# A change to a kernel

A Trainium2 kernel in raw Bass. Each change is traced through the code before it is run; then its result is given, and at the end why.

## The inputs

From the reference program:

~~~python
D_MODEL = 2048
BATCH = 1
SEQ = 512
DEPTH = 1
N_META = 16
SB_HEADS = 8
SB_HEAD_DIM = D_MODEL // 16
SB_WIDTH = SB_HEADS * SB_HEAD_DIM
POOL_WINDOWS = (2, 4, 8, 16)
POOL_GROUPS = len(POOL_WINDOWS)
POOL_WIDTH = D_MODEL // 2
POOL_GROUP_DIM = POOL_WIDTH // POOL_GROUPS
Q_BLOCK = 128
RMS_EPS = 1e-6
IN_SIZES = (SB_WIDTH, SB_WIDTH, SB_WIDTH, SB_WIDTH, POOL_WIDTH, POOL_WIDTH, D_MODEL, D_MODEL)
IN_COLS = sum(IN_SIZES)
DEPTH_2 = 2
MIX_WIDTH = D_MODEL
EPS = 1e-6
BLOCK = 128
NEG = -1e30
SWA_WIDTH = MIX_WIDTH // 2
SWA_HEAD_DIM = 64
SWA_Q_HEADS = SWA_WIDTH // SWA_HEAD_DIM
SWA_KV_HEADS = 2
SWA_GROUP = SWA_Q_HEADS // SWA_KV_HEADS
WINDOW = 128
MLA_WIDTH = MIX_WIDTH - SWA_WIDTH
MLA_V_DIM = 128
MLA_HEADS = MLA_WIDTH // MLA_V_DIM
MLA_NOPE_DIM = 128
MLA_ROPE_DIM = 64
MLA_QK_DIM = MLA_NOPE_DIM + MLA_ROPE_DIM
Q_LORA_RANK = 384
KV_LORA_RANK = 256
ROPE_THETA = 10000.0
A_Q = SWA_Q_HEADS * SWA_HEAD_DIM
A_KV = SWA_KV_HEADS * SWA_HEAD_DIM
A_GATE = SWA_WIDTH
def setup_inputs(seed=0):
    out = dict(first_inputs(seed))
    for name, value in second_inputs(seed + 1).items():
        if name != "x":
            out[name + "_2"] = value
    return out
def setup_inputs(seed=0):
    import zlib
    import numpy as np
    out = dict(_drawn_inputs(seed))
    spreads = {}
    factors = {'meta_tokens': 2.995,
     'norm_gain': 5.166,
     'attn_norm_g_2': 7.321,
     'swa_sinks_2': 29.784,
     'q_a_norm_g_2': 8.0,
     'kv_a_norm_g_2': 8.0,
     'final_norm_g_2': 8.096}
    for name, (base, spread) in spreads.items():
        noise = np.random.default_rng([zlib.crc32(name.encode()), seed]).standard_normal(out[name].shape)
        drawn = base * np.exp(spread * noise) if base else spread * noise
        out[name] = __import__('jax').numpy.asarray(drawn.astype(out[name].dtype))
    for name, factor in factors.items():
        out[name] = (out[name] * factor).astype(out[name].dtype)
    return out
~~~

## The kernel

This version passes the check below. Parts that the changes do not touch are left out, as marked.

~~~python
from contextlib import ExitStack
import numpy as np
import concourse.bass as bass
from concourse import mybir
F32 = mybir.dt.float32
F32R = mybir.dt.float32r
ALU = mybir.AluOpType
ACT = mybir.ActivationFunctionType
AX_X = mybir.AxisListType.X
ds = bass.ds
P = 128
D = 2048
KT = D // P
T = 512
# ... lines 15 to 25 left out
SWA_HEADS, SWA_D = 16, 64
PAIRS = SWA_HEADS // 2
MLA_HEADS, NOPE, ROPE = 8, 128, 64
QKD = NOPE + ROPE
# ... lines 30 to 33 left out
SWA_SCALE = SWA_D ** -0.5
# ... lines 35 to 59 left out
        self.sem = ctx.enter_context(nc.semaphore(name))
# ... lines 61 to 63 left out
def constants():
# ... lines 65 to 77 left out
    inv = np.float32(10000.0) ** (-np.arange(0, ROPE, 2, dtype=np.float32) / np.float32(ROPE))
# ... lines 79 to 83 left out
def build(nc, A, out):
    with ExitStack() as ctx:
        def sig(name, per=1):
            return Signal(nc, ctx, name, per)
        def wait(eng, s, rnd, n=None):
# ... lines 89 to 94 left out
        class Area:
            def __init__(self, start, stop):
                self.start, self.at, self.stop = start, start, stop
            def take(self, name, shape, dt=F32):
                size = 4 * int(np.prod(shape[1:]))
                assert self.at + size <= self.stop, (name, self.at + size - self.stop)
                t = nc.alloc_sbuf_tensor_at(name, shape, dt, offset=self.at)
                self.at += (size + 31) // 32 * 32
                return t
            def again(self):
                return Area(self.start, self.stop)
            def rest(self):
                return Area(self.at, self.stop)
# ... lines 108 to 114 left out
        first_only = Area(whole.at, whole.at + 4 * T)
        whole.at = first_only.stop
# ... lines 117 to 135 left out
        a_area = Area(whole.at, whole.at + 2 * 4 * KT * L)
# ... lines 137 to 144 left out
        a_spare = a2.rest()
# ... lines 146 to 149 left out
        t0n = t0.rest()
# ... lines 151 to 155 left out
        t1h = t1.rest()
# ... lines 157 to 168 left out
        t1m = t1.rest()
        th = t1m.take("th", [P, 2, T])
        ytmp = t1m.take("ytmp", [P, T])
        t1p = t1.rest()
        p_hi, p_lo = t1p.take("p_hi", [P, 2, T], F32R), t1p.take("p_lo", [P, 2, T], F32R)
        u_sb = t1p.take("u_sb", [P, L])
        win = t1p.take("win", [P, 2, L])
        gs = t1p.take("gs", [P, 2, T])
        t2 = t_area.again()
        X = t2.take("X", [P, KT, T])
        nat = t2.rest().take("nat", [P, 2, TB, T])
        m2 = m_area.again()
        sq = m2.take("sq", [P, 2, T])
        acc = m2.take("acc", [P, 2, T])
# ... lines 183 to 196 stand in the diff
        t4 = t_area.again()
        c_hi, c_lo = t4.take("c_hi", [P, 3, T], F32R), t4.take("c_lo", [P, 3, T], F32R)
# ... lines 199 to 205 stand in the diff
        Pm = t4h.rest().take("Pm", [P, MLAC])
        t4w = t4h.rest()
        rope_sw = t4w.take("rope_sw", [P, T])
        rope_a = t4w.take("rope_a", [P, T])
        v_t = t4h.rest().take("v_t", [P, T])
        t4h.at += 4 * MLAC
        mv_hi, mv_lo = t4h.take("mv_hi", [P, T], F32R), t4h.take("mv_lo", [P, T], F32R)
        qn_lo = t4h.take("qn_lo", [P, T], F32R)
        qn_hi = a_spare.take("qn_hi", [P, T], F32R)
        t4l = t4.rest()
        kr_sw, kr_rot = t4l.take("kr_sw", [P, T]), t4l.take("kr_rot", [P, T])
# ... lines 217 to 223 stand in the diff
        att = ctx.enter_context(nc.psum_tensor("att", [P, 4, T], F32))
        att_flat = att[:].rearrange("p a b -> p (a b)")
        z_ps = [att_flat[:, 0:CHUNKS[0][1]], att_flat[:, 2 * T:2 * T + CHUNKS[1][1] - CHUNKS[1][0]]]
        w_loaded = [sig(f"w_loaded{s}", 16) for s in range(2)]
        w_hi_done = [sig(f"w_hi_done{s}") for s in range(2)]
        w_lo_done = [sig(f"w_lo_done{s}") for s in range(2)]
        slab_done = [sig(f"slab_done{s}") for s in range(2)]
        evacuated = [sig(f"evacuated{s}") for s in range(2)]
        const_loaded = sig("const_loaded", 16)
        cleared = sig("cleared")
        const_ready = sig("const_ready")
        vectors_turned, vectors_ready = sig("vectors_turned"), sig("vectors_ready")
# ... lines 236 to 271 left out
        pads_cleared = sig("pads_cleared", 2)
        table_loaded = sig("table_loaded", 32)
        ka_full, qa_full, ga_silu, gb_silu = (sig(n) for n in ("ka_full", "qa_full", "ga_silu", "gb_silu"))
        ka_hi_done, va_turned, va_hi_done, va_ready = (
            sig(n) for n in ("ka_hi_done", "va_turned", "va_hi_done", "va_ready"))
# ... lines 277 to 280 left out
        qa_hi_done, sw_scores = sig("qa_hi_done"), sig("sw_scores")
# ... lines 282 to 290 left out
        qr_hi_done, qr_ready = sig("qr_hi_done"), sig("qr_ready")
        mv_turned, mv_hi_done, mv_ready = sig("mv_turned"), sig("mv_hi_done"), sig("mv_ready")
        ml_scores, ml_max, ml_shift, ml_exp = sig("ml_scores"), sig("ml_max", 4), sig("ml_shift"), sig("ml_exp", 4)
        ml_inv, ml_probs, ml_turned = sig("ml_inv"), sig("ml_probs", 4), sig("ml_turned")
        pt_hi_done, pt_ready = sig("pt_hi_done", 2), sig("pt_ready", 2)
# ... lines 296 to 301 left out
        def plain(ap):
            return ap.bitcast(F32)
# ... lines 304 to 313 left out
        def split_hi(act, half, slot, n=KT, also=None):
# ... lines 315 to 319 left out
            act.activation(w_hi[slot][:, 0:int(n * P)], raw[slot][:, 0:int(n * P)], ACT.Copy).then_inc(
                w_hi_done[slot].sem, 1)
        def split_lo(dve, half, slot, n=KT):
            wait(dve, w_hi_done[slot], half)
            dve.tensor_tensor(w_lo[slot][:, 0:int(n * P)], raw[slot][:, 0:int(n * P)],
                              plain(w_hi[slot][:, 0:int(n * P)]), ALU.subtract).then_inc(w_lo_done[slot].sem, 1)
        def three(pe, out_ap, w_h, w_l, x_h, x_l, start, stop, **kw):
            pe.matmul(out_ap, w_h, x_h, start=start, stop=False, **kw)
            pe.matmul(out_ap, w_h, x_l, start=False, stop=False, **kw)
            return pe.matmul(out_ap, w_l, x_h, start=False, stop=stop, **kw)
        def slab_waits(pe, half, slot):
            wait(pe, w_lo_done[slot], half)
            if not (isinstance(half, int) and half == 0):
                wait(pe, evacuated[slot], half, 0)
        def weights(slot, i):
            return w_hi[slot][:, i * P:(i + 1) * P], w_lo[slot][:, i * P:(i + 1) * P]
        def product(pe, half, slot, hi, lo, nk=KT, wide=False, before=None, dst=None):
            slab_waits(pe, half, slot)
            for k in range(nk):
# ... lines 339 to 341 left out
                if wide:
                    for c in range(2):
                        cols = slice(c * (L // 2), (c + 1) * (L // 2))
                        last = three(pe, acc_ps[:, 2 * slot + c, 0:L // 2], wh, wl, hi[:, k, cols], lo[:, k, cols],
                                     k == 0, k == nk - 1)
                else:
                    last = three(pe, acc_ps[:, 2 * slot, :] if dst is None else dst, wh, wl, hi[:, k, :], lo[:, k, :],
# ... lines 349 to 400 left out
        def pool_first_block(pool):
# ... lines 402 to 417 left out
            pool.memset(plain(k_hi[:, L:LP]), 0.0).then_inc(cleared.sem, 1)
            pool.memset(plain(k_lo[:, L:LP]), 0.0).then_inc(cleared.sem, 1)
# ... lines 420 to 450 left out
        def pe_first_block(pe):
# ... lines 452 to 473 left out
            def scores(h):
                wait(pe, evacuated[0], H_HEADS + 2 * h)
                wait(pe, evacuated[1], H_HEADS + 2 * h)
                for b in range(KB):
                    bank = (0, 1, 2, 2, 2)[b]
                    c0 = (0, 0, 0, NQ[2], NQ[2] + NQ[3])[b]
                    keys = slice(b * P, (b + 1) * P)
                    three(pe, att[:, bank, c0:c0 + NQ[b]], k_hi[:, keys], k_lo[:, keys], q_hi[:, OFF[b]:T],
# ... lines 482 to 502 left out
            def weigh(h):
                wait(pe, a_ready, h)
                wait(pe, V_ready, h)
                for b in range(KB):
                    keys = slice(b * P, (b + 1) * P)
                    c = slice(COL[b], COL[b] + NQ[b])
                    last = three(pe, att[:, 3, OFF[b]:T], V_hi[:, keys], V_lo[:, keys], sp_hi[:, c], sp_lo[:, c],
                                 b == 0, b == KB - 1)
                last.then_inc(o_summed.sem, 1)
            def turn_v(h, first):
                wait(pe, evacuated[0], H_HEADS + 2 * h + 1)
# ... lines 514 to 560 left out
            for g in range(len(WINDOWS)):
                for j in range(5):
# ... lines 563 to 568 left out
                    else:
                        slab_waits(pe, half, slot)
                        wait(pe, p_ready, g)
                        for d in range(2):
                            for c in range(2):
                                wh, wl = weights(slot, 2 * c + d)
                                last = three(pe, acc_ps[:, 2 * slot + d, :], wh, wl, p_hi[:, c, :], p_lo[:, c, :],
# ... lines 576 to 590 left out
        def act_hn(act, stat, columns, gain, last_half):
            wait(act, slab_done[0], last_half)
            wait(act, slab_done[1], last_half)
            for f in range(KT):
                act.activation(a_hi[:, f, :], X[:, f, :], ACT.Copy, scale=gain[:, f:f + 1]).then_inc(hn_hi.sem, 1)
                if f == KT // 2:
                    act_std(act, stat, columns)
        def act_first_block(act):
            wait(act, vectors_ready, 0)
            for f in range(KT):
                wait(act, x_copied, 0, f + 1)
                act.activation(a1_hi[:, f, :], X1[:, f, :], ACT.Copy, scale=gain1[:, f:f + 1]).then_inc(hn_hi.sem, 1)
# ... lines 603 to 607 left out
                if f == 3:
                    act.wait_ge(const_loaded.sem, 16 * N_CONST)
                    act.activation(mask_sb[:], raw[1][:, 0:P], ACT.Copy).then_inc(const_ready.sem, 1)
                    act.activation(mask_causal[:], raw[1][:, P:2 * P], ACT.Copy).then_inc(const_ready.sem, 1)
                    act.activation(later_r[:], raw[1][:, 2 * P:3 * P], ACT.Copy).then_inc(const_ready.sem, 1)
                    act.activation(ident_r[:], ident[:], ACT.Copy).then_inc(const_ready.sem, 1)
                    act.activation(allneg_r[:], ones[:], ACT.Copy, scale=-1.0).then_inc(const_ready.sem, 1)
            split_hi(act, 0, 1)
            act_std(act, 0, 5)
            def softplus(h):
# ... lines 618 to 626 left out
                for c, (lo, hi) in enumerate(CHUNKS):
                    wait(act, z_sp, h, c + 1)
                    act.activation(sp_hi[:, lo:hi], E[:, lo:hi], ACT.Copy).then_inc(sp_hi_done.sem, 1)
            def exponent(h):
# ... lines 631 to 633 left out
                for c, (lo, hi) in enumerate(CHUNKS):
                    wait(act, a_exp, h, c + 1)
                    act.activation(sp_hi[:, lo:hi], E[:, lo:hi], ACT.Copy).then_inc(a_hi_done.sem, 1)
            def gate_and_v(h):
# ... lines 638 to 640 left out
                act.activation(V_hi[:, 0:T], att[:, 3, :], ACT.Copy).then_inc(V_hi_done.sem, 1)
                act.activation(V_hi[:, T:LP], acc_ps[:, 3, 0:P], ACT.Copy).then_inc(V_hi_done.sem, 1)
            def o_part(h):
                wait(act, o_gated, h)
                act.activation(tile_at(O_hi, h), otmp[:], ACT.Copy).then_inc(O_hi_done.sem, 1)
            def head(h, first):
# ... lines 647 to 654 left out
                act.activation(q_hi[:], full1[:, 0:T], ACT.Copy).then_inc(q_hi_done.sem, 1)
# ... lines 656 to 659 left out
                act.activation(k_hi[:, 0:L], full1[:], ACT.Copy).then_inc(k_hi_done.sem, 1)
# ... lines 661 to 667 left out
            def m_gate(i, h0, slot):
                wait(act, m_full[slot], (KT // 2 if h0 == H_MERGE_P else 0) + i)
                act.activation(th[:, slot, :], th[:, slot, :], ACT.Tanh, scale=0.5).then_inc(
                    evacuated[slot].sem, 1)
# ... lines 672 to 686 left out
            def pooled_out(g):
                for d in range(2):
                    wait(act, po_gated, g, d + 1)
                    act.activation(O_hi[:, 2 * g + d, :], win[:, d, 0:T], ACT.Copy).then_inc(PO_hi_done.sem, 1)
# ... lines 691 to 693 left out
            for g in range(len(WINDOWS)):
                for j in range(5):
# ... lines 696 to 699 left out
                    if j in (1, 2):
                        c = j - 1
                        wait(act, p_full, g, c + 1)
                        act.activation(p_hi[:, c, :], win[:, POOLED[g], 0:T], ACT.Copy).then_inc(p_hi_done.sem, 1)
# ... lines 704 to 714 left out
        def act_operand(act, rnd, src, scale, last_half, next_half):
            wait(act, slab_done[1], last_half)
            for f in range(KT):
                wait(act, m_merged, KT * rnd, f + 1)
                act.activation(a_hi[:, f, :], src[:, f, :], ACT.Copy, scale=scale).then_inc(op_hi.sem, 1)
                if f == KT // 2:
                    split_hi(act, next_half, 1)
        def act_out(act, rnd, h0, second, ends=False):
            def squares(f, half, slot):
                wait(act, evacuated[slot], half)
# ... lines 725 to 755 left out
        def dve_lo(dve, out, full, hi, sem):
            dve.tensor_tensor(out, full, plain(hi), ALU.subtract).then_inc(sem, 1)
        def dve_hn(dve, n, f, x, gain, hi, lo):
            wait(dve, hn_hi, n, f + 1)
            dve.scalar_tensor_tensor(lo[:, f, :], x[:, f, :], gain[:, f:f + 1], plain(hi[:, f, :]), ALU.mult,
                                     ALU.subtract).then_inc(hn_lo.sem, 1)
# ... lines 762 to 765 left out
        def dve_first_block(dve):
# ... lines 767 to 793 left out
            def softplus(h):
                wait(dve, z_ready, h)
                for c, (lo, hi) in enumerate(CHUNKS):
                    wait(dve, z_steps, h, c + 5)
                    dve.scalar_tensor_tensor(LS[:, lo:hi], z_ps[c], 0.0, E[:, lo:hi], ALU.min,
                                                           ALU.subtract).then_inc(z_low.sem, 1)
# ... lines 800 to 802 left out
                for c, (lo, hi) in enumerate(CHUNKS):
                    wait(dve, sp_hi_done, h, c + 1)
                    dve_lo(dve, sp_lo[:, lo:hi], E[:, lo:hi], sp_hi[:, lo:hi], sp_ready.sem)
            def exponent(h):
# ... lines 807 to 810 left out
                for c, (lo, hi) in enumerate(CHUNKS):
                    wait(dve, a_hi_done, h, c + 1)
                    dve_lo(dve, sp_lo[:, lo:hi], E[:, lo:hi], sp_hi[:, lo:hi], a_ready.sem)
            def gate_and_v(h):
# ... lines 815 to 817 left out
                dve.scalar_tensor_tensor(gate[:], otmp[:], 1.0, gate[:], ALU.add, ALU.mult).then_inc(
                    evacuated[1].sem, 1)
                wait(dve, V_hi_done, h, 1)
                dve_lo(dve, V_lo[:, 0:T], att[:, 3, :], V_hi[:, 0:T], V_ready.sem)
                wait(dve, V_hi_done, h, 2)
                dve_lo(dve, V_lo[:, T:LP], acc_ps[:, 3, 0:P], V_hi[:, T:LP], V_ready.sem)
            def o_part(h):
                wait(dve, o_summed, h)
                wait(dve, evacuated[1], H_HEADS + 2 * h + 1)
# ... lines 827 to 829 left out
                dve_lo(dve, tile_at(O_lo, h), otmp[:], tile_at(O_hi, h), O_ready.sem)
            def head(h, first):
# ... lines 832 to 839 left out
                dve_lo(dve, q_lo[:], full1[:, 0:T], q_hi[:], evacuated[0].sem)
# ... lines 841 to 844 left out
                wait(dve, evacuated[0], H_HEADS + 2 * h)
                dve.tensor_tensor(wide_sb(full1[:]), wide_ps(1), wide_sb(rb1[:]), ALU.mult).then_inc(k_full.sem, 1)
                wait(dve, k_hi_done, h)
                dve_lo(dve, k_lo[:, 0:L], full1[:], k_hi[:, 0:L], evacuated[1].sem)
# ... lines 849 to 852 left out
                dve.tensor_tensor(wide_sb(vT[:, 0:L]), wide_ps(0), wide_sb(rb1[:]), ALU.mult).then_inc(
                    evacuated[0].sem, 1)
# ... lines 855 to 858 left out
            def merged(i, s, h0, again):
                f = 2 * i + s
                wait(dve, slab_done[s], h0 + 2 * i + 1)
                wait(dve, evacuated[s], h0 + 2 * i)
# ... lines 863 to 865 left out
                dve.scalar_tensor_tensor(dst, th[:, s, :], 1.0, acc_ps[:, 2 * s, :], ALU.add, ALU.mult).then_inc(
                    evacuated[s].sem, 1)
                if again:
                    wait(dve, evacuated[s], h0 + 2 * i + 1)
# ... lines 870 to 891 left out
            def pooled_out(g):
                n = 5 * g + 4
                half, slot = H_POOL + n // 2, n % 2
                wait(dve, evacuated[(n - 1) % 2], H_POOL + (n - 1) // 2)
# ... lines 896 to 901 left out
                dve.tensor_tensor(O_lo[:, 2 * g:2 * g + 2, :], win[:, :, 0:T], plain(O_hi[:, 2 * g:2 * g + 2, :]),
                                  ALU.subtract).then_inc(evacuated[slot].sem, 1)
# ... lines 904 to 907 left out
            for g, w in enumerate(WINDOWS):
                for j in range(5):
# ... lines 910 to 916 left out
                    if j in (1, 2):
# ... lines 918 to 921 left out
                        dve.tensor_tensor(wide_sb(u_sb[:]), wide_ps(slot), wide_sb(rb1[:]), ALU.mult).then_inc(
                            evacuated[slot].sem, 1)
                        wait(dve, evacuated[slot], half)
                        if c == 1:
                            wait(dve, p_ready, g, 1)
                        elif g > 0:
                            last = 5 * g - 1
                            wait(dve, evacuated[last % 2], H_POOL + last // 2)
# ... lines 930 to 937 left out
                        dve.scalar_tensor_tensor(win[:, b, 0:T], src[:, META:L], 1.0 / w, u_sb[:, META:L], ALU.mult,
                                                 ALU.subtract).then_inc(p_full.sem, 1)
                        wait(dve, p_hi_done, g, c + 1)
                        dve_lo(dve, p_lo[:, c, :], win[:, b, 0:T], p_hi[:, c, :], p_ready.sem)
                    if j in (3, 4):
# ... lines 943 to 946 left out
                        dve.scalar_tensor_tensor(gs[:, j - 3, :], win[:, j - 3, 0:T], 1.0, gs[:, j - 3, :],
                                                 ALU.add, ALU.mult).then_inc(evacuated[slot].sem, 1)
# ... lines 949 to 977 left out
        def dve_operand(dve, rnd, src, scale, next_half):
            for f in range(KT):
                wait(dve, op_hi, rnd, f + 1)
                dve.scalar_tensor_tensor(a_lo[:, f, :], src[:, f, :], scale, plain(a_hi[:, f, :]), ALU.mult,
                                         ALU.subtract).then_inc(op_lo.sem, 1)
                if f == KT // 2:
                    split_lo(dve, next_half, 1)
        def dve_out(dve, rnd, h0, second, ends=False):
            def add(f, half, slot):
                wait(dve, slab_done[slot], half)
                src = att[:, 3, :] if isinstance(f, int) and f == 0 and rnd > 1 else acc_ps[:, 2 * slot, :]
                dve.tensor_tensor(tile_at(X, f), src, tile_at(X, f), ALU.add).then_inc(
                    evacuated[slot].sem, 1)
# ... lines 991 to 1041 left out
        def head_ps(hb):
            return att_flat[:, 2 * T * hb:2 * T * hb + 2 * T]
        def sp_second_block(sp):
            for l in range(DEPTH):
# ... lines 1046 to 1050 left out
                with sp.Fori(1, PAIRS + 1) as p:
                    for s in range(2):
# ... lines 1053 to 1055 left out
                        for g in range(2):
                            sp.dma_start(
                                raw[s][:].rearrange("p (k g c) -> p k g c", g=2, c=SWA_D)[:, :, g, :],
                                paired[s][:, :, g, ds(p * SWA_D - SWA_D, SWA_D)]).then_inc(
                                    (w_loaded[s], pair_loaded[s])[g].sem, 16)
                for j, c0 in enumerate((CQ0, CQ0 + P, CQ0 + 2 * P, CKV0, CKV0 + P, KR0 - ROPE)):
# ... lines 1062 to 1074 left out
                by_pair = wo[0:SWA_HEADS * SWA_D].rearrange("(g k q) n -> g q k n", g=2, k=PAIRS)
                rest = wo[SWA_HEADS * SWA_D:D].rearrange("(k p) n -> p k n", p=P)
                with sp.Fori(1, KT // 2 + 1) as i:
                    half = h0 + L_OUT - 1 + i
                    for s in range(2):
# ... lines 1080 to 1082 left out
                        for g in range(2):
                            sp.dma_start(raw[s][g * SWA_D:(g + 1) * SWA_D, 0:PAIRS * P].rearrange(
                                "q (k n) -> q k n", n=P), by_pair[g][:, :, c]).then_inc(out_rows_loaded[s].sem, 16)
                        sp.dma_start(raw[s][:, PAIRS * P:KT * P].rearrange("p (k n) -> p k n", n=P),
                                     rest[:, :, c]).then_inc(w_loaded[s].sem, 16)
        def pool_second_block(pool):
            for l in range(DEPTH):
                h0 = H_L[l]
                for c in range(4):
                    if l == 0:
                        wait(pool, x_rescaled, 0, 4 * c + 4)
                    elif c == 0:
                        wait(pool, evacuated[1], h0 - 1)
                    pool.dma_start(residual_t[:, 4 * c:4 * c + 4, :], X[:, 4 * c:4 * c + 4, :]).then_inc(
                        x_saved[c].sem, 16)
                if l > 0:
                    wait(pool, qr_turned, MLA_HEADS * l - 1)
                pool.dma_start(table[:], const["distance"]).then_inc(table_loaded.sem, 16)
# ... lines 1101 to 1107 stand in the diff
                wait(pool, slab_done[1], h0 + L_OUT - 1)
                for c in range(4):
                    if c == 2:
                        wait(pool, ml_scores, MLA_HEADS * l + MLA_HEADS - 1)
                    pool.dma_start(X[:, 4 * c:4 * c + 4, :], residual_t[:, 4 * c:4 * c + 4, :]).then_inc(
                        x_back[c].sem, 16)
        def pe_second_block(pe):
            for l in range(DEPTH):
                h0 = H_L[l]
                def h_tile(k):
                    wait(pe, hn_lo, 1 + l, k + 1)
                    if k == 4:
# ... lines 1120 to 1130 left out
                def sw_turn(p):
                    for hb in range(2):
                        wait(pe, sw_probs, PAIRS * l + p, hb + 1)
                        for b, k in SW_BLOCKS:
                            c = 2 * T * hb + sw_col(b, k)
                            last = pe.transpose(att_flat[:, c:c + P], S[:, hb, b, (k - b + 1) * P:(k - b + 2) * P],
                                                ident[:])
                        last.then_inc(sw_turned.sem, 1)
                def sw_weigh(p):
                    wait(pe, pa_ready, PAIRS * l + p)
                    for hb in range(2):
                        for k in range(TB):
                            n = min(2 * P, T - k * P)
                            c = slice(2 * P * k, 2 * P * k + n)
                            last = three(pe, acc_ps[:, 1 + 2 * hb, k * P:k * P + n], kblock(va_hi, k),
                                         kblock(va_lo, k), pa_hi[:, hb, c], pa_lo[:, hb, c], k == 0, k == TB - 1,
                                         skip_group_check=True)
                    last.then_inc(sw_summed.sem, 1)
                def sw_score(p):
                    wait(pe, evacuated[0], h0 + L_SWA + p)
                    for hb in range(2):
# ... lines 1152 to 1159 stand in the diff
                    if first:
                        wait(pe, evacuated[1], h0)
                        for b in range(TB):
                            last = pe.transpose(att[:, 0, b * P:(b + 1) * P], kblock(va_t, b), ident[:])
                        last.then_inc(va_turned.sem, 1)
                    else:
                        sw_turn(p - 1)
                    product(pe, h0 + L_SWA + p, 1, a_hi, a_lo)
                    if first:
                        wait(pe, va_ready, l)
                        wait(pe, pads_cleared, l)
                    else:
# ... lines 1172 to 1187 left out
                def latent_products(h, first):
                    half = h0 + L_GB0 + h
                    slab_waits(pe, half, 1)
                    def unit(bank, at, step, hi, lo, nk, c0):
                        for k in range(nk):
                            if first:
                                wait(pe, c_ready, l, c0 + k + 1)
                            cs = slice(at + step * k, at + step * k + P)
                            last = three(pe, acc_ps[:, bank, :], w_hi[1][:, cs], w_lo[1][:, cs], hi[:, k, :],
# ... lines 1197 to 1204 left out
                    unit(1, ROPE, QKD, c_hi, c_lo, 3, 0)
# ... lines 1206 to 1208 left out
                def ml_turn(h):
                    wait(pe, ml_probs, MLA_HEADS * l + h)
                    for b in range(TB):
                        for k in range(b + 1):
                            c, m = PT_COL[k] + (b - k) * P, MLA_PLACE[b] + k * P
                            last = pe.transpose(att_flat[:, c:c + P], Pm[:, m:m + P], ident[:])
                    last.then_inc(ml_turned.sem, 1)
                def ml_weigh(h):
                    wait(pe, pt_ready, MLA_HEADS * l + h)
                    for k in range(TB):
                        c = slice(PT_COL[k], PT_COL[k] + T - k * P)
                        last = three(pe, acc_ps[:, 1, k * P:T], kblock(mv_hi, k), kblock(mv_lo, k), pt_hi[:, c],
                                     pt_lo[:, c], k == 0, k == TB - 1)
                    last.then_inc(ml_summed.sem, 1)
                def ml_turn_v(h):
                    for b in range(TB):
                        last = pe.transpose(acc_ps[:, 3, b * P:(b + 1) * P], kblock(v_t, b), ident[:])
                    last.then_inc(mv_turned.sem, 1)
                def ml_score(h):
                    wait(pe, qr_ready, MLA_HEADS * l + h)
                    r = slice(ROPE, P)
                    for b in range(TB):
# ... lines 1231 to 1238 stand in the diff
                def between_heads(h, weigh=True):
                    wait(pe, evacuated[1], h0 + L_GB0 + h)
                    if weigh:
                        ml_weigh(h - 1)
                    ml_turn_v(h)
                    ml_score(h)
                def spread(k):
                    if k == 2:
                        pe_spread(pe, 2 + 2 * l, four(None, 1) + four(None, 2, 4))
                product(pe, h0 + L_GB0, 0, a_hi, a_lo, before=spread, dst=att[:, 3, :])
                latent_products(0, True)
                product(pe, h0 + L_GB0 + 1, 0, a_hi, a_lo, dst=att[:, 3, :])
# ... lines 1251 to 1258 left out
                def out_part(slot, ks, dst):
                    for k in ks:
                        wait(pe, op_lo, 1 + l, k + 1)
                        wh, wl = weights(slot, k)
                        last = three(pe, dst, wh, wl, a_hi[:, k, :], a_lo[:, k, :], k == 0, k == KT - 1)
# ... lines 1264 to 1267 left out
                wait(pe, evacuated[0], ho, 0)
# ... lines 1269 to 1277 left out
                with pe.Fori(1, KT // 2) as i:
                    for s in range(2):
                        product(pe, ho + i, s, a_hi, a_lo)
            wait(pe, sq_added, 1 + DEPTH)
            pe_token_sums(pe, 1 + 2 * DEPTH, [(acc[:, 0, t * P:(t + 1) * P], P) for t in range(TB)])
        def act_second_block(act):
            r = slice(ROPE, P)
            halves = ((ROPE, ROPE + 32), (ROPE + 32, ROPE))
            for l in range(DEPTH):
                h0 = H_L[l]
                R = PAIRS * l
                split_hi(act, h0, 1)
                split_hi(act, h0 + 1, 0, also=(pair_loaded[0], R))
# ... lines 1291 to 1297 stand in the diff
                def softmax(p):
                    for hb in range(2):
                        wait(act, sw_shift, R + p, hb + 1)
                        for b in range(TB):
                            act.activation(S[:, hb, b, :], S[:, hb, b, :], ACT.Exp, bias=st[:, hb, 1, b:b + 1],
                                           accum_out=st[:, hb, 3, b:b + 1]).then_inc(sw_exp.sem, 1)
                        wait(act, sw_sink, R + p, hb + 1)
                        act.activation(st[:, hb, 2, :], st[:, hb, 2, :], ACT.Exp).then_inc(sw_exp.sem, 1)
                def turned(p):
                    wait(act, ga_silu, R + p)
                    for hb in range(2):
                        wait(act, sw_turned, R + p, hb + 1)
                        act.activation(pa_hi[:, hb, :], head_ps(hb)[:, 0:PTC], ACT.Copy).then_inc(pa_hi_done.sem, 1)
                def pair(p, first, last=False):
                    split_hi(act, h0 + L_SWA + p, 1, also=(pair_loaded[1], R + p))
                    if not first:
                        gate(p - 1)
# ... lines 1315 to 1321 stand in the diff
                    else:
                        turned(p - 1)
                pair(0, True)
                with act.Fori(1, PAIRS - 1) as p:
                    pair(p, False)
                pair(PAIRS - 1, False, last=True)
                def latent(j):
                    wait(act, evacuated[j % 2], h0 + L_LATENT + j // 2)
                    if j in (2, 4):
                        wait(act, lat_added, l, j // 2)
                    dst = c_acc[:, j // 3, :] if j in (0, 3) else c_sq[:]
                    act.activation(dst, c_raw[:, j, :], ACT.Square).then_inc(lat_squared.sem, 1)
                for j in range(6):
                    split_hi(act, h0 + L_LATENT + (j + 1) // 2, (j + 1) % 2)
                    if j == 0:
                        gate(PAIRS - 1)
                        softmax(PAIRS - 1)
                    else:
                        latent(j - 1)
                    if j == 1:
                        turned(PAIRS - 1)
                        wait(act, sw_summed, R + PAIRS - 1)
                def rotate(src, dst, scale, swapped):
                    for to, frm in halves:
                        act.activation(dst[to:to + 32, :], src[frm:frm + 32, :], ACT.Copy, scale=scale).then_inc(
                            swapped.sem, 1)
                act_std(act, 2 + 2 * l, 8)
                split_hi(act, h0 + L_GB0, 1, QKV_TILES, also=(kvb_loaded, MLA_HEADS * l))
# ... lines 1350 to 1355 stand in the diff
                    dst = c_hi[:, j, :] if j < 3 else kv_hi[:, j - 3, :]
                    act.activation(dst, c_n[:, j % 2, :], ACT.Copy).then_inc(c_hi_done.sem, 1)
                M0 = MLA_HEADS * l
                def gate_b(h):
                    wait(act, evacuated[0], h0 + L_GB0 + h)
                    act.activation(tanh_b[:], tile_at(Y, 8 + h), ACT.Tanh).then_inc(gb_tanh.sem, 1)
                def values(h):
                    wait(act, mv_turned, M0 + h)
                    act.activation(mv_hi[:], acc_ps[:, 3, :], ACT.Copy).then_inc(mv_hi_done.sem, 1)
                def softmax_b(h):
                    wait(act, ml_shift, M0 + h)
                    for b in range(TB):
                        m, n = MLA_PLACE[b], (b + 1) * P
                        act.activation(Pm[:, m:m + n], att_flat[:, m:m + n], ACT.Exp, bias=mst[:, 1, b:b + 1],
                                       accum_out=mst[:, 2, b:b + 1]).then_inc(ml_exp.sem, 1)
                def head_parts(h, first):
                    wait(act, slab_done[1], h0 + L_GB0 + h)
                    if not first:
                        wait(act, ml_turned, M0 + h - 1)
                    rotate(acc_ps[:, 1, :], rope_sw, MLA_SCALE, qr_swapped)
                    act.activation(qn_hi[:], acc_ps[:, 0, :], ACT.Copy, scale=MLA_SCALE).then_inc(qn_hi_done.sem, 1)
# ... lines 1377 to 1383 stand in the diff
                        wait(act, gb_silu, M0 + h + 1)
                    for lo, hi in PT_CHUNKS:
                        act.activation(pt_hi[:, lo:hi], att_flat[:, lo:hi], ACT.Copy).then_inc(pt_hi_done.sem, 1)
                split_hi(act, h0 + L_GB0 + 1, 0)
                gate_b(0)
                split_hi(act, h0 + L_GB0 + 1, 1, QKV_TILES, also=(kvb_loaded, M0 + 1))
                head_parts(0, True)
                def step_qkv(h):
                    values(h - 1)
                    gate_b(h)
                    softmax_b(h - 1)
                def step_gb(h):
# ... lines 1396 to 1409 left out
                def operand(fs):
                    for f in fs:
# ... lines 1412 to 1415 left out
                        act.activation(a_hi[:, f, :], Y[:, f, :], ACT.Copy).then_inc(op_hi.sem, 1)
# ... lines 1417 to 1431 left out
        def dve_second_block(dve):
            r = slice(ROPE, P)
# ... lines 1434 to 1437 left out
                dve.tensor_tensor(sw[r, :], sw[r, :], table[r, T:2 * T], ALU.mult).then_inc(turned.sem, 1)
                wait(dve, turned, rnd)
                dve.tensor_tensor(rot[r, :], rot[r, :], sw[r, :], ALU.add).then_inc(total.sem, 1)
            for l in range(DEPTH):
                h0 = H_L[l]
                R = PAIRS * l
                if l > 0:
                    split_lo(dve, h0, 1)
                split_lo(dve, h0 + 1, 0)
                wait(dve, slab_done[0], h0)
                wait(dve, rb_ready, 1 + l)
                dve.tensor_tensor(full2[:], acc_ps[:, 0, :], rb2[:], ALU.mult).then_inc(ka_full.sem, 1)
# ... lines 1450 to 1456 stand in the diff
                                             ALU.mult).then_inc(evacuated[1].sem, 1)
                def gate(p):
                    y = tile_at(Y, p)
                    wait(dve, ga_tanh, R + p)
                    dve.scalar_tensor_tensor(y, tanh_a[:], 1.0, y, ALU.add, ALU.mult).then_inc(ga_silu.sem, 1)
                def column(t, head):
                    return t[:, head:head + 1] if isinstance(head, int) else t[:, ds(head, 1)]
                def softmax(p, split=None):
                    wait(dve, sw_scores, R + p)
                    flat = [S[:, hb, :, :].rearrange("p b k -> p (b k)") for hb in range(2)]
                    for hb in range(2):
                        dve.scalar_tensor_tensor(flat[hb], table[:], column(slopes, p + 8 * hb), head_ps(hb), ALU.mult,
# ... lines 1469 to 1490 left out
                def turned(p):
                    for hb in range(2):
                        wait(dve, pa_hi_done, R + p, hb + 1)
                        dve_lo(dve, pa_lo[:, hb, :], head_ps(hb)[:, 0:PTC], pa_hi[:, hb, :], pa_ready.sem)
                def weighed(p):
                    wait(dve, sw_summed, R + p)
                    wait(dve, ga_silu, R + p)
                    for hb in range(2):
                        q = slice(hb * SWA_D, (hb + 1) * SWA_D)
                        y = tile_at(Y, p)[q, :]
                        dve.tensor_tensor(y, acc_ps[q, 1 + 2 * hb, :], y, ALU.mult).then_inc(sw_y.sem, 1)
                def pair(p, first, second=False):
                    if first:
                        split_lo(dve, h0 + L_SWA + p, 1)
                        wait(dve, slab_done[1], h0)
                        dve.tensor_tensor(va_t[:], acc_ps[:, 2, :], rb2[:], ALU.mult).then_inc(evacuated[1].sem, 1)
                    else:
                        if not second:
                            weighed(p - 2)
                        gate_scaled(p - 1)
                        softmax(p - 1, split=lambda: split_lo(dve, h0 + L_SWA + p, 1))
                    split_lo(dve, h0 + L_SWA + p + 1, 0)
                    wait(dve, slab_done[0], h0 + L_SWA + p)
# ... lines 1514 to 1520 stand in the diff
                    else:
                        gate(p - 1)
                        turned(p - 1)
                pair(0, True)
                dve.wait_ge(table_loaded.sem, 32 * l + 16)
                for c in range(2, 4):
                    wait(dve, x_saved[c], 1 + l)
                pair(1, False, True)
                with dve.Fori(2, PAIRS) as p:
                    pair(p, False)
                def latent(j):
                    wait(dve, slab_done[j % 2], h0 + L_LATENT + j // 2)
                    dve.tensor_tensor(c_raw[:, j, :], acc_ps[:, 2 * (j % 2), :], rb2[:], ALU.mult).then_inc(
                        evacuated[j % 2].sem, 1)
# ... lines 1535 to 1562 left out
                rotated(kr_full, kr_sw, kr_rot, 1.0, kr_swapped, kr_turned, kr_sum, l)
                wait(dve, kr_hi_done, l)
                dve_lo(dve, kr_lo[r, :], kr_rot[r, :], kr_hi[r, :], evacuated[1].sem)
                wait(dve, rstd_spread, 2 + 2 * l)
                def latent_low(j):
                    wait(dve, c_hi_done, l, j + 1)
                    dst, hi = (c_lo[:, j, :], c_hi[:, j, :]) if j < 3 else (kv_lo[:, j - 3, :], kv_hi[:, j - 3, :])
                    dve_lo(dve, dst, c_n[:, j % 2, :], hi, c_ready.sem)
                for j in range(5):
# ... lines 1572 to 1574 left out
                    elif j == 0:
                        wait(dve, evacuated[1], h0 + L_LATENT + 2)
# ... lines 1577 to 1582 left out
                def gate_b_scaled(h):
                    wait(dve, slab_done[0], h0 + L_GB0 + h)
                    dve.scalar_tensor_tensor(tile_at(Y, 8 + h), att[:, 3, :], 0.5, rb2[:], ALU.mult,
                                             ALU.mult).then_inc(evacuated[0].sem, 1)
# ... lines 1587 to 1595 left out
                def values(h):
                    wait(dve, mv_hi_done, M0 + h)
                    dve_lo(dve, mv_lo[:], acc_ps[:, 3, :], mv_hi[:], mv_ready.sem)
                def softmax_b(h, gates=True):
                    wait(dve, ml_scores, M0 + h)
                    for b in range(TB):
                        m, n = MLA_PLACE[b], (b + 1) * P
                        dve.tensor_reduce(mst[:, 0, b:b + 1], att_flat[:, m:m + n], AX_X, ALU.max).then_inc(
# ... lines 1604 to 1608 left out
                    wait(dve, ml_exp, M0 + h)
                    dve.reciprocal(mst[:, 3, :], mst[:, 2, :]).then_inc(ml_inv.sem, 1)
                    wait(dve, ml_inv, M0 + h)
                    for b in range(TB):
                        m, n = MLA_PLACE[b], (b + 1) * P
                        dve.tensor_scalar(Pm[:, m:m + n], Pm[:, m:m + n], mst[:, 3, b:b + 1], None,
                                          ALU.mult).then_inc(ml_probs.sem, 1)
                def head_parts(h):
                    rotated(acc_ps[:, 1, :], rope_sw, rope_a, MLA_SCALE, qr_swapped, qr_turned, qr_sum, M0 + h)
                    wait(dve, qn_hi_done, M0 + h)
                    dve.scalar_tensor_tensor(qn_lo[:], acc_ps[:, 0, :], MLA_SCALE, plain(qn_hi[:]), ALU.mult,
                                             ALU.subtract)
# ... lines 1621 to 1627 stand in the diff
                        dve_lo(dve, pt_lo[:, lo:hi], att_flat[:, lo:hi], pt_hi[:, lo:hi], pt_ready.sem)
                split_lo(dve, h0 + L_GB0 + 1, 0)
                gate_b_scaled(0)
                gate_b(0)
                split_lo(dve, h0 + L_GB0 + 1, 1, QKV_TILES)
                head_parts(0)
                split_lo(dve, h0 + L_GB0 + 2, 0)
                gate_b_scaled(1)
                values(0)
                softmax_b(0)
                def step_qkv(h):
                    weighed_b(h - 2)
# ... lines 1640 to 1655 left out
                def operand(fs):
                    for f in fs:
                        wait(dve, op_hi, 1 + l, f + 1)
                        dve_lo(dve, a_lo[:, f, :], Y[:, f, :], a_hi[:, f, :], op_lo.sem)
# ... lines 1660 to 1698 left out
        def act_finish(act):
            for c in range(KT // 4):
# ... lines 1701 to 1704 left out
                act.activation(nat[:, c % 2, 0, :], acc_ps[:, 0, :], ACT.Copy, scale=tok_r[:, 0:1])
                act.activation(nat[:, c % 2, 1, :], acc_ps[:, 1, :], ACT.Copy, scale=tok_r[:, 1:2]).then_inc(
# ... lines 1707 to 1767 left out
~~~

## The check

Each version is built for the chip and then run in the instruction-level simulator with its race detector on. The run must end, and the outputs must be finite and agree with the reference within bounds. A version can fail by a data race, a semaphore race, a deadlock, NaN or inf, wrong values, a read of memory that it has not written, or a refusal by the build. The simulator fills memory that was never written with NaN and refuses most reads of bytes that still belong to an earlier tile. The race detector takes semaphore waits and drains, with what follows from them, as order. Queue order serves between TensorE's matmuls and transposes, except in the row-tile case below; on another engine it does not order a compute instruction's write after an earlier compute instruction's read, whatever the distance. It also counts as data races, when nothing orders them, two engines on one PSUM bank and 32-partition quadrant, reads included; two matmuls from different row tiles of one tiling mode into one bank and quadrant; and two Pool instructions in which different Q7 cores both read or both write the same 16 partitions, the cores being counted from each operand's start partition. A wait on an engine's compute instruction covers its earlier compute instructions. Most reads of SBUF or PSUM bytes last written under another tensor's name are refused, padding included.

## Change 1, to the kernel above

~~~diff
--- before.py
+++ after.py
@@ -183,14 +183,15 @@
         sq2 = m2.take("sq2", [P, 2, T])
         Y = m_area.again().take("Y", [P, KT, T])
         t3 = t_area.again()
-        ka_hi, ka_lo = t3.take("ka_hi", [P, P + T], F32R), t3.take("ka_lo", [P, P + T], F32R)
+        ka_hi, ka_lo = t3.take("ka_hi", [P, 2, P + T], F32R), t3.take("ka_lo", [P, P + T], F32R)
         va_hi, va_lo = t3.take("va_hi", [P, T], F32R), t3.take("va_lo", [P, T], F32R)
-        qa_hi, qa_lo = t3.take("qa_hi", [P, T], F32R), t3.take("qa_lo", [P, T], F32R)
+        qa_both = t3.take("qa_both", [P, 2, T], F32R)
         S = t3.take("S", [P, 2, 4, 2 * P])
         st = t3.take("st", [P, 2, 5, 4])
         PTC = 7 * P
         pa_at = t3.at
         pa_hi, pa_lo = t3.take("pa_hi", [P, 2, PTC], F32R), t3.take("pa_lo", [P, 2, PTC], F32R)
+        late = t3.rest()
         full2 = t3.take("full2", [P, T])
         va_t = t3.rest().take("va_t", [P, T])
         tanh_a = Area(pa_at, pa_at + 4 * T).take("tanh_a", [P, T])
@@ -199,7 +200,7 @@
         kv_hi, kv_lo = t4.take("kv_hi", [P, 2, T], F32R), t4.take("kv_lo", [P, 2, T], F32R)
         kr_hi, kr_lo = t4.take("kr_hi", [P, T], F32R), t4.take("kr_lo", [P, T], F32R)
         t4h = t4.rest()
-        qr_hi, qr_lo = t4h.take("qr_hi", [P, T], F32R), t4h.take("qr_lo", [P, T], F32R)
+        qr_both = t4h.take("qr_both", [P, T], F32R)
         kn_hi, kn_lo = t4h.take("kn_hi", [P, T], F32R), t4h.take("kn_lo", [P, T], F32R)
         tanh_b = t4h.rest().take("tanh_b", [P, T])
         pt_hi, pt_lo = t4h.take("pt_hi", [P, MLAC], F32R), t4h.take("pt_lo", [P, MLAC], F32R)
@@ -217,7 +218,7 @@
         kr_full = t4l.rest().take("kr_full", [P, T])
         c_sq = t4l.rest().take("c_sq", [P, T])
         c_n = t4l.take("c_n", [P, 2, T])
-        t4c = t3.rest()
+        t4c = late
         c_raw = t4c.take("c_raw", [P, 5, T])
         c_acc = t4c.take("c_acc", [P, 2, T])
         acc_ps = ctx.enter_context(nc.psum_tensor("acc_ps", [P, 4, T], F32))
@@ -1101,7 +1102,7 @@
                 for c in range(2):
                     wait(pool, x_saved[c], 1 + l)
                 wait(pool, hn_lo, 1 + l)
-                pool.memset(plain(ka_hi[:, 0:P]), 0.0).then_inc(pads_cleared.sem, 1)
+                pool.memset(plain(ka_hi[:, :, 0:P]), 0.0).then_inc(pads_cleared.sem, 1)
                 pool.memset(plain(ka_lo[:, 0:P]), 0.0).then_inc(pads_cleared.sem, 1)
                 wait(pool, sw_masked, PAIRS * l + PAIRS - 1)
                 pool.dma_start(table[:], const["rope"]).then_inc(table_loaded.sem, 16)
@@ -1152,8 +1153,9 @@
                         r = slice(hb * SWA_D, (hb + 1) * SWA_D)
                         for b in range(TB):
                             q, k = slice(b * P, (b + 1) * P), slice(b * P, (b + 2) * P)
-                            last = three(pe, head_ps(hb)[:, 2 * P * b:2 * P * (b + 1)], qa_hi[r, q], qa_lo[r, q],
-                                         ka_hi[r, k], ka_lo[r, k], True, True)
+                            out_ap = head_ps(hb)[:, 2 * P * b:2 * P * (b + 1)]
+                            pe.matmul(out_ap, qa_both[:, hb, q], ka_hi[:, hb, k], start=True, stop=False)
+                            last = pe.matmul(out_ap, qa_both[r, hb, q], ka_lo[r, k], start=False, stop=True)
                     last.then_inc(sw_scores.sem, 1)
                 def pair(p, first):
                     product(pe, h0 + L_SWA + p, 0, a_hi, a_lo)
@@ -1231,8 +1233,8 @@
                         q, n, m = slice(b * P, (b + 1) * P), (b + 1) * P, MLA_PLACE[b]
                         three(pe, att_flat[:, m:m + n], qn_hi[:, q], qn_lo[:, q], kn_hi[:, 0:n], kn_lo[:, 0:n],
                               True, False)
-                        three(pe, att_flat[:, m:m + n], qr_hi[r, q], qr_lo[r, q], kr_hi[r, 0:n], kr_lo[r, 0:n],
-                              False, False)
+                        pe.matmul(att_flat[:, m:m + n], qr_both[:, q], kr_hi[:, 0:n], start=False, stop=False)
+                        pe.matmul(att_flat[:, m:m + n], qr_both[r, q], kr_lo[r, 0:n], start=False, stop=False)
                         last = pe.matmul(att_flat[:, m + b * P:m + n], ident_r[:], mask_causal[:], start=False,
                                          stop=True)
                     last.then_inc(ml_scores.sem, 1)
@@ -1291,7 +1293,12 @@
                 wait(act, ka_full, l)
                 for c in range(2):
                     wait(act, x_saved[c], 1 + l)
-                act.activation(ka_hi[:, P:P + T], full2[:], ACT.Copy).then_inc(ka_hi_done.sem, 1)
+                for hb in range(2):
+                    own = slice(hb * SWA_D, (hb + 1) * SWA_D)
+                    for half in range(2):
+                        last = act.activation(ka_hi[half * SWA_D:(half + 1) * SWA_D, hb, P:P + T], full2[own, :],
+                                              ACT.Copy)
+                last.then_inc(ka_hi_done.sem, 1)
                 def gate(p):
                     wait(act, evacuated[1], h0 + L_SWA + p)
                     act.activation(tanh_a[:], tile_at(Y, p), ACT.Tanh).then_inc(ga_tanh.sem, 1)
@@ -1315,7 +1322,10 @@
                         softmax(p - 1)
                     split_hi(act, h0 + L_SWA + p + 1, 0, also=None if last else (pair_loaded[0], R + p + 1))
                     wait(act, qa_full, R + p)
-                    act.activation(qa_hi[:], full2[:], ACT.Copy).then_inc(qa_hi_done.sem, 1)
+                    for hb in range(2):
+                        own = slice(hb * SWA_D, (hb + 1) * SWA_D)
+                        last = act.activation(qa_both[own, hb, :], full2[own, :], ACT.Copy)
+                    last.then_inc(qa_hi_done.sem, 1)
                     if first:
                         wait(act, va_turned, l)
                         act.activation(va_hi[:], att[:, 0, :], ACT.Copy).then_inc(va_hi_done.sem, 1)
@@ -1350,6 +1360,7 @@
                 wait(act, kr_scaled, l)
                 rotate(kr_full, kr_sw, 1.0, kr_swapped)
                 wait(act, kr_sum, l)
+                act.activation(kr_hi[0:ROPE, :], kr_rot[r, :], ACT.Copy)
                 act.activation(kr_hi[r, :], kr_rot[r, :], ACT.Copy).then_inc(kr_hi_done.sem, 1)
                 for j in range(5):
                     wait(act, c_full, l, j + 1)
@@ -1377,7 +1388,7 @@
                     wait(act, qr_sum, M0 + h)
                     act.activation(v_t[:], acc_ps[:, 3, :], ACT.Copy)
                     act.activation(kn_hi[:], acc_ps[:, 2, :], ACT.Copy).then_inc(kn_hi_done.sem, 1)
-                    act.activation(qr_hi[r, :], rope_a[r, :], ACT.Copy).then_inc(qr_hi_done.sem, 1)
+                    act.activation(qr_both[r, :], rope_a[r, :], ACT.Copy).then_inc(qr_hi_done.sem, 1)
                 def turned_b(h):
                     wait(act, ml_turned, M0 + h)
                     if not (isinstance(h, int) and h == MLA_HEADS - 1):
@@ -1450,7 +1461,11 @@
                 if l == 0:
                     dve_rescale(dve, range(KT // 2, KT))
                 wait(dve, ka_hi_done, l)
-                dve_lo(dve, ka_lo[:, P:P + T], full2[:], ka_hi[:, P:P + T], evacuated[0].sem)
+                for hb in range(2):
+                    own = slice(hb * SWA_D, (hb + 1) * SWA_D)
+                    last = dve.tensor_tensor(ka_lo[own, P:P + T], full2[own, :], plain(ka_hi[own, hb, P:P + T]),
+                                             ALU.subtract)
+                last.then_inc(evacuated[0].sem, 1)
                 def gate_scaled(p):
                     wait(dve, slab_done[1], h0 + L_SWA + p)
                     dve.scalar_tensor_tensor(tile_at(Y, p), acc_ps[:, 2, :], 0.5, rb2[:], ALU.mult,
@@ -1514,7 +1529,11 @@
                     dve.scalar_tensor_tensor(full2[:], acc_ps[:, 0, :], SWA_SCALE, rb2[:], ALU.mult,
                                              ALU.mult).then_inc(qa_full.sem, 1)
                     wait(dve, qa_hi_done, R + p)
-                    dve_lo(dve, qa_lo[:], full2[:], qa_hi[:], evacuated[0].sem)
+                    for hb in range(2):
+                        own, other = (slice(b * SWA_D, (b + 1) * SWA_D) for b in (hb, 1 - hb))
+                        last = dve.tensor_tensor(qa_both[other, hb, :], full2[own, :], plain(qa_both[own, hb, :]),
+                                                 ALU.subtract)
+                    last.then_inc(evacuated[0].sem, 1)
                     if first:
                         wait(dve, va_hi_done, l)
                         dve_lo(dve, va_lo[:], att[:, 0, :], va_hi[:], va_ready.sem)
@@ -1621,7 +1640,7 @@
                     wait(dve, kn_hi_done, M0 + h)
                     dve_lo(dve, kn_lo[:], acc_ps[:, 2, :], kn_hi[:], evacuated[1].sem)
                     wait(dve, qr_hi_done, M0 + h)
-                    dve_lo(dve, qr_lo[r, :], rope_a[r, :], qr_hi[r, :], qr_ready.sem)
+                    dve_lo(dve, qr_both[0:ROPE, :], rope_a[r, :], qr_both[r, :], qr_ready.sem)
                 def turned_b(h):
                     for c, (lo, hi) in enumerate(PT_CHUNKS):
                         wait(dve, pt_hi_done, M0 + h, c + 1)
~~~

### Trace

1. The hunks in order.
 - Areas, t3: `ka_hi` becomes [P,2,640], `qa_both` [P,2,512] replaces `qa_hi`/`qa_lo`, and `late` is marked before `full2`.
 - Areas, t4: `qr_both` [P,512] replaces `qr_hi` and `qr_lo`. `t4c = late`.
 - Pool: the pad memset covers both slots of `ka_hi`; it signals `pads_cleared`.
 - PE `sw_score`: one 128-row matmul plus one 64-row matmul per block, into att banks 0-3.
 - PE `ml_score`: a 128-row and a 64-row matmul replace three 64-row ones, in att.
 - ACT: four copies into `ka_hi`, two into `qa_both`, one more into `kr_hi`, and `qr_both[r]`. Semaphores are `ka_hi_done`, `qa_hi_done`, `kr_hi_done`, `qr_hi_done`.
 - DVE: `ka_lo` in two halves, `qa_both[other]` in two halves, `qr_both[0:ROPE]`. Semaphores are `evacuated[0]`, `qr_ready`.

2. t3 offsets from the start of `t_area`, in bytes: `ka_hi` 0-5120, `ka_lo` to 7680, `va_hi`/`va_lo` to 11776, `qa_both` to 15872, `S` to 24064, `st` to 24224, `pa_hi` to 31392, `pa_lo` to 38560, `full2` to 40608. `X` is at 0-32768 of the same area, four chunks of 8192. Is any new write into a chunk that is not yet saved? ACT waits for `x_saved[0]` and `x_saved[1]` (bytes below 16384) before writing `ka_hi`. In pair 0 it also writes `qa_both` (up to 15872) and `va_hi` (up to 9728). `S`, `st` and `pa` come after DVE's `for c in range(2, 4): wait(dve, x_saved[c], 1 + l)`. The enlarged t3 stays within those waits.

3. Does the doubled pad leave anything unwritten? `pool.memset(plain(ka_hi[:, :, 0:P]), 0.0)` writes columns 0-127 of both slots, and ACT writes 128-639. For hb=0 the source is partitions 0-63, sent to 0-63 and 64-127 of slot 0; hb=1 mirrors it. Block 3 reads keys 384-639, the last column of the slot. `pads_cleared` still gets two increments. Both slots are written in full.

4. `sw_score` arithmetic: in slot hb, `own` holds q_hi and `other` holds q_lo, and both halves of `ka_hi[:, hb]` hold this head's k_hi. The 128-row product is q_hi·k_hi + q_lo·k_hi. The second matmul, `qa_both[r, hb, q]` by `ka_lo[r, k]`, gives q_hi·k_lo. Those are the three old terms. Do different row tiles of one mode meet in a bank? hb=0 uses banks 0-1 with rows 0-63 and hb=1 uses banks 2-3 with rows 64-127; the 128-row matmul is another tiling mode. `start=True` falls on each block's first matmul, after the previous block in that bank is finished, so clearing bits does no harm.

5. DVE operands: `full2[own, :]` and `qa_both[own, hb, :]` start in one quadrant, so the Trainium skill's VectorE hang on two SBUF inputs from different quadrants does not arise. `rope_a[r, :]` and `qr_both[r, :]` both start at 64. The unsignalled first half in each loop is followed by a signalled instruction on the same engine, which a wait covers. `qa_hi_done`, `ka_hi_done` and `evacuated[0]` keep one increment per round.

6. `c_raw[:, 0, :]` now lies on `full2` (38560-40608). Does DVE `latent(0)` overwrite it before the last pair's reads finish? ACT's read is covered by `qa_hi_done`. DVE's own read ends in `evacuated[0]`; PE's `slab_waits` needs that count before the next slab in slot 0, and `latent(0)` waits for that slab's `slab_done[0]`. That suspicion closes. `va_t` lies under `c_raw[:, 1, :]`; its PE reads belong to pair 0, long before on the same chain.

7. t4 offsets, with sizes 4·512·n: `c_hi`/`c_lo` 0-12288, `kv_hi`/`kv_lo` to 20480, `kr_hi`/`kr_lo` to 24576. Formerly `qr_hi`/`qr_lo` ran to 28672 and `kn_hi`/`kn_lo` to 32768, so `pt_hi` began at 32768, exactly where `X` ends. Now `qr_both` ends at 26624, `kn_lo` at 30720, and both `tanh_b` and `pt_hi` begin at 30720.

8. `tanh_b` (30720-32768) now lies on `c_n[:, 1, :]`. `gate_b(0)` on ACT waits for `evacuated[0]` from `gate_b_scaled(0)`, which DVE issues after every `latent_low`, and those waited for `c_hi_done`. Reads by both engines are ordered before the write. `kn_hi` on `kr_rot` closes through `wait(act, qr_sum, M0 + h)`, an increment DVE makes after its `kr_lo` subtract.

9. Does `pt_hi` at 30720 meet the restored `X`? Pool's lines are
`if c == 2: wait(pool, ml_scores, MLA_HEADS * l + MLA_HEADS - 1)` and
`pool.dma_start(X[:, 4 * c:4 * c + 4, :], residual_t[:, 4 * c:4 * c + 4, :])`.
For c=3 the DMA writes bytes 24576-32768. Its only waits are the earlier `slab_done[1]` one and `ml_scores` of head 7. That suits `kr`, `qr_both` and `kn`, whose last reads are in that score. It does not suit `pt_hi`: after `ml_scores` of head 7 come the exponent, `ml_probs`, `ml_turn(7)`, then ACT's `turned_b(7)` writing `pt_hi[:, lo:hi]`, DVE reading it for `pt_lo`, and PE's `ml_weigh(7)` reading it. Its first 2048 bytes, columns 0-511, lie in `X[:, 15, :]`.

10. Does anything order the two? The printed waits before that ACT write are `ml_turned` and, except for the last head, `gb_silu`; neither follows from `x_back[3]`. Pool waits for none of `ml_turned`, `pt_hi_done` or `ml_summed`. So the DMA's write and the ACT write of `pt_hi` are unordered. Even a lucky order would be wrong: one side loses either the residual tile 15 or the probabilities. Before the change the DMA stopped at byte 32768, where `pt_hi` began.

11. Remaining places. `ml_score`: `qr_both[:, q]` has lo in 0-63 and hi in 64-127, and `kr_hi` now holds the key part in both halves, so the sum is right. Reuse of `qr_both` by head h+1 follows `ml_turned` of head h, after PE's reads. `c_sq` lies on `pa_hi`, and ACT waits for `sw_summed` of the last pair before writing it.

12. Weighing: the stacking algebra, the waits and t3 all hold. The one fault is a placement effect: dropping one 2048-byte tile pulls `pt_hi` under the last chunk of `X`, which Pool reloads during the last head's softmax. It occurs already in layer 0 and no printed wait removes it on any schedule. The forecast is a data race between the Pool DMA into `X` and the accesses of `pt_hi`; wrong values or a stale-name read would be secondary forms of the same overlap.

Verdict before the run: it fails with a data race (chance of passing: 3 in 100).

### Result

The version failed with a data race.

~~~text
RaceCondition: Single-core race (core 0)
WRITE(pt_hi_133) without proper synchronization with prior op WRITE(X_105) that updates x_back3 to 32, but this WRITE only waited on x_back3 >= 16. The prior op is SDMA packets on SWDGE queue 0 (qPoolDynamic) engines 0,1,2,3,4,5,6,7,8,9,10,11,12,13,14,15 (#17 on engine 0).
Prior Instruction I-770 :  PL DMACopy out=[dt.float32@X_105_set+6144:[[8192, 128], [512, 4], [1, 512]]] in=[dt.float32@residual_set+786432:[[512, 128], [65536, 4], [1, 512]]] queue=qPoolDynamic mode=Copy oob_is_err=True cce_op=AluOpType.bypass single_packet=False ant_dge_precooked=False  update:S[x_back3]+=16
Current Instruction I-7668 : ACT Activation wait:S[ml_turned]>=8 out=[dt.float32r@pt_hi_133_set:[[1280, 128], [1, 1024]]] in=[dt.float32@att_set:[[2048, 128], [1, 1024]], 0, 1, 0] func=ActivationFunctionType.Copy  update:S[pt_hi_done]++1
~~~

## Trying a fix

Step 9 found it: I-770 writes `X` from element 6144, byte 24576, to 32768, taking x_back3 to 32; I-7668, after ml_turned>=8, writes `pt_hi` from 30720, with only x_back3>=16 known. Restoring the dropped 2048 bytes after `qr_both` moves `pt_hi` and `tanh_b` clear of `X`.

~~~diff
--- before.py
+++ after.py
@@ -202,4 +202,5 @@
         t4h = t4.rest()
         qr_both = t4h.take("qr_both", [P, T], F32R)
+        t4h.at += 4 * T
         kn_hi, kn_lo = t4h.take("kn_hi", [P, T], F32R), t4h.take("kn_lo", [P, T], F32R)
         tanh_b = t4h.rest().take("tanh_b", [P, T])
~~~

`kn_hi` returns to byte 28672, `kn_lo` to 30720, and `tanh_b` and `pt_hi` to 32768, where `X` stops. Later tiles of t4 regain the offsets of the passing version, ending at 54272, so the space total is proven. `c_raw` and `c_acc` stay 512 bytes higher than formerly and end at 52896; their overlaps with `Pm`, `mv_hi` and `qn_lo` follow old orderings. The remaining risk is a fault in layer 1, or after this write, that the race hid. Chance of passing: 88 in 100.

The patched version passed the check.

The pass confirms that the added 2048 bytes cure the fault: `pt_hi` and `tanh_b` lie beyond `X`, with no wait added. Only the t4 space that dropping `qr_lo` had freed is given up; the stacked operands and shorter matmul sequences stay. No printed place needs a second mend. The run shows no hidden fault in layer 1, but gives no offsets, and the patched version was not run on a chip.

## Why change 1 failed

The deciding rule comes from the message: a write over bytes that a DMA writes has to be ordered after that DMA's completion, as by a wait for its full increment, unless the DMA is itself ordered after the last use of what was written there. The Trainium skill's DMA page likewise gives the completion semaphore as the author's ordering. Before the change, placement alone protected `pt_hi`, which began where `X` ends. A chip would be exposed too: a DMA landing before ACT's write loses residual tile 15, and one landing between that write and its readers corrupts probabilities (not run).

The trace in hindsight. Steps 7, 9 and 10 decided it. The message confirms the DMA's range and the missing wait; it does not print the offset of `pt_hi`, which comes from the count.

Step 10 is false in "Even a lucky order would be wrong: one side loses". A DMA landing after PE's `ml_weigh(7)` and DVE have read `pt_hi` loses nothing.

The areas, offsets and t3 sums recount correctly. The pass of the patched version settles for the checker the doubts closed in steps 2 to 6 and 11, whose lines it keeps unchanged. Step 8's overlaps of `tanh_b` with `c_n` and of `kn_hi` with `kr_rot` are gone there, so that pass does not test them.

To carry over. When a change adds, resizes, moves or drops a buffer in a hand-placed area, recompute the offset of every buffer that this moves or resizes and compare it with the other views of those bytes, including a DMA that reloads one of them late.
